# A change to a kernel

A Trainium2 kernel in raw Bass. Each change is traced through the code before it is run; then its result is given, and at the end why.

## The inputs

From the reference program:

~~~python
D_MODEL = 1024
BATCH = 1
SEQ = 1024
DEPTH = 1
DEC_BATCH = 8
DEC_SEQ = 16
PAST_LEN = 256
CHUNK = 64
EPS = 1e-6
NEG_INF = -1e30
N_HEADS_A = 8
N_KV_A = 2
GROUP_A = N_HEADS_A // N_KV_A
HEAD_DIM_A = 64
WINDOW = 128
WIN_CHUNKS = WINDOW // CHUNK
BAND = (WIN_CHUNKS + 1) * CHUNK
N_HEADS_B = 4
DK_B = 128
DV_B = 256
Q_A = N_HEADS_A * HEAD_DIM_A
KV_A = N_KV_A * HEAD_DIM_A
Q_B = N_HEADS_B * DK_B
V_B = N_HEADS_B * DV_B
D_IN = Q_A + 2 * KV_A + 2 * Q_B + 2 * V_B + 2 * D_MODEL
SPLITS = (Q_A,
          Q_A + KV_A,
          Q_A + 2 * KV_A,
          Q_A + 2 * KV_A + Q_B,
          Q_A + 2 * KV_A + 2 * Q_B,
          Q_A + 2 * KV_A + 2 * Q_B + V_B,
          Q_A + 2 * KV_A + 2 * Q_B + 2 * V_B)
N_KEYS = 128
N_EXPERTS = N_KEYS * N_KEYS
PEER_HEADS = 8
PEER_QDIM = 256
PEER_HALF = PEER_QDIM // 2
PEER_TOPK = 16
PEER_BLOCK = 128
kernel_name = 'streaming_swa_retention_peer_step'
_drawn_inputs = setup_inputs
def setup_inputs(seed: int = 0) -> dict:
    key = jax.random.key(seed)
    ks = jax.random.split(key, 20)
    f32 = jnp.float32
    def nrm(k, shape, scale):
        return jax.random.normal(k, shape, f32) * scale
    return {
        'x_prompt': nrm(ks[0], (BATCH, SEQ, D_MODEL), 1.0),
        'x_sample': nrm(ks[1], (DEC_BATCH, DEC_SEQ, D_MODEL), 1.0),
        'cache_swa_k': nrm(ks[2], (DEPTH, DEC_BATCH, WINDOW, N_KV_A, HEAD_DIM_A), 1.0),
        'cache_swa_v': nrm(ks[3], (DEPTH, DEC_BATCH, WINDOW, N_KV_A, HEAD_DIM_A), 1.0),
        'state_ret': nrm(ks[4], (DEPTH, DEC_BATCH, N_HEADS_B, DK_B, DV_B), 0.5),
        'norm_mix': 1.0 + nrm(ks[5], (DEPTH, D_MODEL), 0.01),
        'w_in': nrm(ks[6], (DEPTH, D_MODEL, D_IN), D_MODEL ** -0.5),
        'b_gate': nrm(ks[7], (DEPTH, 2 * D_MODEL), 0.02),
        'attn_sinks': nrm(ks[8], (DEPTH, N_HEADS_A), 0.5),
        'w_branch_a': nrm(ks[9], (DEPTH, Q_A, D_MODEL), Q_A ** -0.5),
        'w_branch_b': nrm(ks[10], (DEPTH, V_B, D_MODEL), V_B ** -0.5),
        'w_out': nrm(ks[11], (DEPTH, D_MODEL, D_MODEL), D_MODEL ** -0.5),
        'norm_ffn': 1.0 + nrm(ks[12], (DEPTH, D_MODEL), 0.01),
        'peer_w_q': nrm(ks[13], (DEPTH, D_MODEL, PEER_HEADS * PEER_QDIM), D_MODEL ** -0.5),
        'peer_sub_k1': nrm(ks[14], (DEPTH, N_KEYS, PEER_HALF), PEER_HALF ** -0.5),
        'peer_sub_k2': nrm(ks[15], (DEPTH, N_KEYS, PEER_HALF), PEER_HALF ** -0.5),
        'peer_u': nrm(ks[16], (DEPTH, N_EXPERTS, D_MODEL), D_MODEL ** -0.5),
        'peer_v': nrm(ks[17], (DEPTH, N_EXPERTS, D_MODEL), PEER_HEADS ** -0.5),
        'norm_final': 1.0 + nrm(ks[18], (D_MODEL,), 0.01),
    }
def setup_inputs(seed=0):
    import zlib
    import numpy as np
    out = dict(_drawn_inputs(seed))
    spreads = {}
    factors = {'norm_mix': 3.317,
     'b_gate': 5.9,
     'attn_sinks': 33.064,
     'norm_ffn': 12.088,
     'norm_final': 33.398}
    for name, (base, spread) in spreads.items():
        noise = np.random.default_rng([zlib.crc32(name.encode()), seed]).standard_normal(out[name].shape)
        drawn = base * np.exp(spread * noise) if base else spread * noise
        out[name] = jnp.asarray(drawn.astype(out[name].dtype))
    for name, factor in factors.items():
        out[name] = (out[name] * factor).astype(out[name].dtype)
    return out
~~~

## The kernel

This version passes the check below. Parts that the changes do not touch are left out, as marked.

~~~python
import math
from contextlib import ExitStack
import concourse.bass as bass
import numpy as np
from concourse import mybir
P = 128
D = 1024
KT = D // P
SEQ, DEC_B, DEC_S = 1024, 8, 16
NB = 1 + SEQ // P
CHUNK, WINDOW, EPS, NEG = 64, 128, 1e-6, -1e30
HA, KV, GRP, HD = 8, 2, 4, 64
HB, DK, DV = 4, 128, 256
QA, KA, VA, QB, KB, VB, RG, GA, GB, D_IN = (0, 512, 640, 768, 1280, 1792, 2816, 3840, 4864, 5888)
WT = 16
WC = D_IN // WT
# ... lines 17 to 27 left out
def shape_tables():
# ... lines 29 to 39 left out
    intra = np.stack([np.where(n >= m, np.exp((n - m) * g), 0.0) for g in lg], 1) * DK ** -0.5
    same = (m // DEC_S) == (n // DEC_S)
    intra_s = intra * same[:, None, :]
    into = np.exp((np.arange(P) + 1.0)[None, :] * lg[:, None])
    into_s = np.exp((np.arange(P) % DEC_S + 1.0)[None, :] * lg[:, None])
    out = np.exp((P - 1.0 - np.arange(P))[:, None] * lg[None, :]) * DK ** -0.5
    out_s = np.exp((DEC_S - 1.0 - np.arange(P) % DEC_S)[:, None] * lg[None, :]) * DK ** -0.5
    out_s = out_s[:, None, :] * (np.arange(P)[:, None, None] // DEC_S == np.arange(DEC_B)[None, :, None])
    t = {
        "ident": np.eye(P), "alibi": alibi, "alibi_s": alibi_s, "intra": intra, "intra_s": intra_s,
# ... lines 50 to 53 left out
class Steps:
    def __init__(self, eng, sem, base=0):
        self.eng, self.sem, self.base, self.n = eng, sem, base, 0
    def did(self, ins):
        ins.then_inc(self.sem, 1)
        self.n += 1
    def settle(self):
        self.eng.wait_ge(self.sem, self.base + self.n)
DVE_B = 2
DVE_C = 15
STEPS_C = 1 + (NB - 1) * DVE_B
def trunk_kernel(nc, t, o):
    V, S, G, T = nc.vector, nc.scalar, nc.gpsimd, nc.tensor
    ctx = ExitStack()
    with ctx:
        def sb(stack, name, shape, dt=f32):
            return stack.enter_context(nc.sbuf_tensor(name, shape, dt))
        def sem(name):
            return ctx.enter_context(nc.semaphore(name))
        def dram(name, shape, dt=f32):
            return nc.dram_tensor(name, shape, dt, kind="Internal").ap()
        z_d = dram("z_d", (NB * P, D_IN))
# ... lines 76 to 79 left out
        ps = ctx.enter_context(nc.psum_tensor("ps", [P, 8, 512], f32))
        ident = sb(ctx, "ident", [P, P])
        s_const = sem("s_const")
        def bank(b, n=1):
            return ps[:, b:b + n, :].rearrange("p b n -> p (b n)")
        def rows(ap, blk):
            return ap[bass.ds(blk * P, P), :] if not isinstance(blk, int) else ap[blk * P:(blk + 1) * P, :]
# ... lines 87 to 96 left out
        Z = sb(first, "Z0", [P, D_IN])
        with ExitStack() as a:
# ... lines 99 to 103 left out
            with nc.Block() as block:
                @block.sync
                def _(sp):
                    sp.dma_start(gm[:], t["norm_mix"]).then_inc(s_g, 16)
                    sp.dma_start(xg0[:], t["x_t"][:, 0:P].rearrange("(k p) n -> p k n", p=P)).then_inc(s_xt, 16)
                    for p in range(WT // 2):
                        if p == 1:
                            sp.dma_start(xn[:], t["x"].rearrange("(b p) d -> p b d", p=P)).then_inc(s_x, 16)
                            sp.dma_start(ident[:], t["ident"]).then_inc(s_const, 16)
# ... lines 113 to 117 left out
                def _(act):
# ... lines 119 to 126 left out
                    for n in range(WT):
                        act.wait_ge(s_mm, n + 1)
                        S.activation(Z[:, n * WC:(n + 1) * WC], ps[:, n % AB, 0:WC], ACT.Copy, scale=rstd[:, 0:1]).then_inc(s_zact, 1)
                @block.vector
                def _(v):
                    v.wait_ge(s_g, 16)
                    v.wait_ge(s_xt, 16)
                    for k in range(KT):
                        V.tensor_scalar(xg0[:, k, :], xg0[:, k, :], gm[:, k:k + 1], None, ALU.mult).then_inc(s_xg, 1)
                    v.wait_ge(s_ssq, NB)
                    V.tensor_scalar(ssq[:], ssq[:], 1.0 / D, EPS, ALU.mult, ALU.add).then_inc(s_ms, 1)
# ... lines 138 to 140 left out
                def _(pe):
                    pe.wait_ge(s_xg, KT)
                    for n in range(WT):
                        p = n // 2
                        if n % 2 == 0:
                            pe.wait_ge(s_w[p % 2], 16 * (p // 2 + 1))
                        if n >= AB:
                            pe.wait_ge(s_zact, n - AB + 1)
                        for k in range(KT):
                            mm = T.matmul(ps[:, n % AB, 0:WC], xg0[:, k, :], w0[:, p % 2, n % 2, k, :],
                                          start=(k == 0), stop=(k == KT - 1))
                        mm.then_inc(s_mm, 1)
        names = ("z1 z2 xld t1 qkv scores sm_s sm_m sm_mx sm_neg sm_d es exp den rden prob pt ptc oat "
                 "oatc st atm ro rok kvp stn stats var rs rstd yn silu ysil yt ytc ga gates ya mixa "
                 "mixb mix mixt mixtc wo x1 ssq2 ms2 sq2 r2 h2 x1st h2st keep kdec").split()
        s = {n: sem("b_" + n) for n in names}
        s_bw, s_bt, s_cache, s_stl, s_sto = sem("b_weights"), sem("b_tables"), sem("b_cache"), sem("b_state_in"), sem("b_state_out")
        s_copy, s_samp, s_wb, s_fin = sem("b_cache_copy"), sem("b_sample_tables"), sem("b_wb_wo"), sem("b_final_rows")
        s_zero, s_qm, s_kdm, s_sread, s_supd, s_smm = sem("b_zero"), sem("b_qm"), sem("b_kdm"), sem("b_sread"), sem("b_supd"), sem("b_smm")
        s_vstep, s_qbd, s_tab = sem("b_dve_step"), sem("b_qbd"), sem("b_prompt_tables")
        def block_buffers(b_, tag):
            return [sb(b_, n + tag, [P] + shape) for n, shape in (
# ... lines 163 to 165 left out
                ("qbT", [HB, P]), ("kbT", [HB, P]), ("atm", [HB, P]), ("oaT", [GRP, P]), ("yn", [HB, DV]), ("yT", [KT, P]),
                ("bg", [2 * D]), ("gf", [D]), ("wa", [4, D]), ("sink", [HA]), ("mx", [HA]), ("ngm", [HA]), ("es", [HA]),
                ("rs", [HA]), ("stats", [HB, 6]), ("mv", [HB, 2]), ("sdv", [HB]), ("sm2", [4]))]
        with first as b_:
            X, Pr, PT, qbT, kbT, atm, oaT, yn, yT, bg, gf, wa, sink, mx, ngm, es, rs, stats, mv, sdv, sm2 = block_buffers(b_, "_s")
            sink_s = sb(b_, "sink_col", [P, 1])
            with ExitStack() as keys:
                kcT = sb(keys, "kcT", [P, DEC_B, WINDOW + DEC_S])
            HO = sb(b_, "HO_s", [P, D])
            sb(b_, "keys_rest", [P, DEC_B * (WINDOW + DEC_S) - D])
            vc = sb(b_, "vc", [P, DEC_B, P])
            vn = sb(b_, "vn", [DEC_S, DEC_B, P])
            qbd = sb(b_, "qbd", [P, DEC_B, P])
            alibi_s = sb(b_, "alibi_s", [P, WINDOW + DEC_S])
            intra_s = sb(b_, "intra_s", [P, HB, P])
            into_s = sb(b_, "into_s", [P, HB, P])
            out_s = sb(b_, "out_s", [P, DEC_B, HB])
            st_s = sb(b_, "st_s", [P, HB, DEC_B, DV])
            wb = sb(b_, "wb_s", [P, KT, D])
            with ExitStack() as masked:
# ... lines 186 to 197 stand in the diff
                g.wait_ge(s["x1"], blk + 1)
                g.sem_inc(s_pool, 1)
                g.dma_start(rows(x1_d, blk), X[:]).then_inc(s["x1st"], 16)
# ... lines 201 to 211 stand in the diff
                for k in range(KT):
                    mm = T.transpose(ps[:, 4 + k // 4, (k % 4) * P:(k % 4 + 1) * P], z(RG + P * k, P), ident[:])
                mm.then_inc(s["yt"], 1)
            def pe_branches(pe, blk):
                pe.wait_ge(s["ytc"], blk + 1)
                pe.wait_ge(s["oatc"], blk + 1)
                for n in range(2):
                    for k in range(4):
                        T.matmul(bank(4 + n), oaT[:, k, :], wa[:, k, n * 512:(n + 1) * 512], start=(k == 0), stop=(k == 3))
                for n in range(2):
                    for k in range(KT):
                        mm = T.matmul(bank(6 + n), yT[:, k, :], wb[:, k, n * 512:(n + 1) * 512], start=(k == 0), stop=(k == KT - 1))
                mm.then_inc(s["ya"], 1)
            def pe_mix_transposes(pe, blk):
                pe.wait_ge(s["mix"], blk + 1)
                for k in range(KT):
                    mm = T.transpose(ps[:, 4 + k // 4, (k % 4) * P:(k % 4 + 1) * P], z(GA + P * k, P), ident[:])
                mm.then_inc(s["mixt"], 1)
            def pe_output(pe, blk):
                pe.wait_ge(s["mixtc"], blk + 1)
                for n in range(2):
                    for k in range(KT):
                        mm = T.matmul(bank(6 + n), yT[:, k, :], wo[:, k, n * 512:(n + 1) * 512], start=(k == 0), stop=(k == KT - 1))
                mm.then_inc(s["wo"], 1)
            def pe_scores_b(pe, blk):
                for h in range(HB):
                    mm = T.matmul(ps[:, 6, h * P:(h + 1) * P], kbT[:, h, :], qbT[:, h, :], start=True, stop=True)
                mm.then_inc(s["st"], 1)
            def act_exps(act, blk, width):
                act.wait_ge(s["sm_d"], blk + 1)
                S.activation(es[:], es[:], ACT.Exp).then_inc(s["es"], 1)
                for h in range(HA):
                    e = S.activation(Pr[:, h, 0:width], Pr[:, h, 0:width], ACT.Exp, bias=ngm[:, h:h + 1], accum_out=rs[:, h:h + 1])
                e.then_inc(s["exp"], 1)
            def act_gate(act, blk):
                act.wait_ge(s["z2"], 16 * blk + 16)
                S.activation(z(RG, D), z(RG, D), ACT.Silu).then_inc(s["silu"], 1)
            def act_sigmoids(act, blk):
                act.wait_ge(s["ga"], blk + 1)
                S.activation(z(GA, 2 * D), z(GA, 2 * D), ACT.Sigmoid).then_inc(s["gates"], 1)
# ... lines 252 to 254 left out
            def act_mix(act, blk):
                act.wait_ge(s["mixt"], blk + 1)
# ... lines 257 to 260 left out
            def act_norm2(act, blk):
                act.wait_ge(s["x1"], blk + 1)
# ... lines 263 to 265 left out
            def dve_softmax(v, blk, width, sinks, step):
                pr = Pr[:, :, 0:width]
                v.wait_ge(s["sm_s"], blk + 1)
                V.tensor_reduce(mx[:], pr, op=ALU.max, axis=AX.X).then_inc(s["sm_m"], 1)
                v.wait_ge(s["sm_m"], blk + 1)
                V.tensor_tensor(mx[:], mx[:], sinks, ALU.max).then_inc(s["sm_mx"], 1)
                v.wait_ge(s["sm_mx"], blk + 1)
                V.tensor_scalar(ngm[:], mx[:], -1.0, None, ALU.mult).then_inc(s["sm_neg"], 1)
                V.tensor_tensor(es[:], sinks, mx[:], ALU.subtract).then_inc(s["sm_d"], 1)
            def dve_probs(v, blk, width):
                pr = Pr[:, :, 0:width]
                v.wait_ge(s["exp"], blk + 1)
                V.tensor_tensor(rs[:], rs[:], es[:], ALU.add).then_inc(s["den"], 1)
                v.wait_ge(s["den"], blk + 1)
                V.reciprocal(rs[:], rs[:]).then_inc(s["rden"], 1)
                v.wait_ge(s["rden"], blk + 1)
                V.tensor_tensor(pr, pr, rs[:].unsqueeze(2).to_broadcast([P, HA, width]), ALU.mult).then_inc(s["prob"], 1)
            def dve_retention_norm(v, blk, b0, step):
                v.wait_ge(s["ro"], blk + 1)
                for h in range(HB):
                    q = V.bn_stats(stats[:, h, :], ps[:, b0 + h // 2, (h % 2) * DV:(h % 2 + 1) * DV])
                step.did(q)
                step.settle()
# ... lines 289 to 297 left out
                for h in range(HB):
                    q = V.tensor_scalar(yn[:, h, :], ps[:, b0 + h // 2, (h % 2) * DV:(h % 2 + 1) * DV],
                                        mv[:, h, 0:1], sdv[:, h:h + 1], ALU.subtract, ALU.mult)
                q.then_inc(s["yn"], 1)
            def dve_gate(v, blk):
                v.wait_ge(s["yn"], blk + 1)
                v.wait_ge(s["silu"], blk + 1)
                V.tensor_tensor(z(RG, D), z(RG, D), yn[:].rearrange("p h n -> p (h n)"), ALU.mult).then_inc(s["ysil"], 1)
                V.tensor_tensor(z(GA, 2 * D), z(GA, 2 * D), bg[:], ALU.add).then_inc(s["ga"], 1)
            def dve_merge(v, blk):
                v.wait_ge(s["gates"], blk + 1)
                v.wait_ge(s["ya"], blk + 1)
                V.tensor_tensor(z(GA, D), z(GA, D), bank(4, 2), ALU.mult).then_inc(s["mixa"], 1)
                V.tensor_tensor(z(GB, D), z(GB, D), bank(6, 2), ALU.mult).then_inc(s["mixb"], 1)
                v.wait_ge(s["mixb"], blk + 1)
                V.tensor_tensor(z(GA, D), z(GA, D), z(GB, D), ALU.add).then_inc(s["mix"], 1)
            def dve_residual(v, blk):
                v.wait_ge(s["wo"], blk + 1)
                v.wait_ge(s["xld"], 16 * blk + 16)
                V.tensor_tensor(X[:], X[:], bank(6, 2), ALU.add).then_inc(s["x1"], 1)
            def dve_norm2(v, blk):
                v.wait_ge(s["ssq2"], blk + 1)
                V.tensor_scalar(sm2[:, 1:2], sm2[:, 0:1], 1.0 / D, EPS, ALU.mult, ALU.add).then_inc(s["ms2"], 1)
# ... lines 321 to 323 left out
                V.scalar_tensor_tensor(HO[:], X[:], sm2[:, 3:4], gf[:], ALU.mult, ALU.mult).then_inc(s["h2"], 1)
            with nc.Block() as block:
                @block.sync
                def _(sp):
                    sp.sem_inc(s["z1"], 16)
                    sp.sem_inc(s["z2"], 16)
                    sp.dma_start(z_d[0:P, KA:QB], z(KA, QB - KA)).then_inc(s_kv, 16)
# ... lines 331 to 337 left out
                    for h in range(HB):
                        sp.dma_start(st_s[:, h], t["state"].rearrange("(b h p) v -> h p b v", h=HB, p=DK)[h]).then_inc(s_stl, 16)
                    sp.wait_ge(s_kv, 16)
                    sp.dma_start(vn[:], z_d[0:P, VA:VA + P].rearrange("(b n) c -> n b c", n=DEC_S)).then_inc(s_cache, 16)
# ... lines 342 to 345 left out
                    for src, dst, lo in ((t["cache_k"], o["kc"], KA), (t["cache_v"], o["vc"], VA)):
                        r = dst.rearrange("(b w) c -> b w c", w=WINDOW)
                        sp.dma_start(r[:, 0:WINDOW - DEC_S], src.rearrange("(b w) c -> b w c", w=WINDOW)[:, DEC_S:]).then_inc(s_copy, 16)
                        sp.dma_start(r[:, WINDOW - DEC_S:], z_d[0:P, lo:lo + P].rearrange("(b n) c -> b n c", n=DEC_S)).then_inc(s_copy, 16)
# ... lines 350 to 352 left out
                    for h in range(HB):
                        sp.wait_ge(s_supd, h + 1)
                        sp.dma_start(o["ss"].rearrange("(b h p) v -> h p b v", h=HB, p=DK)[h], st_s[:, h]).then_inc(s_sto, 16)
# ... lines 356 to 364 left out
                def _(pe):
                    pe.wait_ge(s_const, 16)
                    pe_transposes(pe, 0)
                    pe.wait_ge(s_qbd, 1)
                    pe.wait_ge(s["qkv"], 2)
                    for b in range(DEC_B):
                        mm = T.matmul(ps[:, 4 + b // 2, (b % 2) * 144:(b % 2) * 144 + 144], qbd[:, b, :], kcT[:, b, :], start=True, stop=True)
                    mm.then_inc(s["scores"], 1)
                    pe.wait_ge(s["prob"], 1)
                    for b in range(DEC_B):
                        T.transpose(ps[:, b // 4, (b % 4) * P:(b % 4 + 1) * P], Pr[:, b, 0:P], ident[:])
                    for b in range(DEC_B):
                        mm = T.transpose(ps[0:DEC_S, 2 + b // 4, (b % 4) * P:(b % 4 + 1) * P], Pr[:, b, P:P + DEC_S], ident[:])
                    mm.then_inc(s["pt"], 1)
                    pe.wait_ge(s["ptc"], 2)
                    for b in range(DEC_B):
                        for kv in range(KV):
                            d = ps[HD * kv:HD * kv + HD, 4, :].rearrange("p (j t) -> p j t", j=GRP)[:, :, b * DEC_S:(b + 1) * DEC_S]
                            T.matmul(d, vc[:, b, HD * kv:HD * kv + HD], PT[:, b, 0, HD * kv:HD * kv + HD], start=True, stop=False)
                            mm = T.matmul(d, vn[:, b, HD * kv:HD * kv + HD], PT[0:DEC_S, b, 1, HD * kv:HD * kv + HD], start=False, stop=True)
                    mm.then_inc(s["oat"], 1)
                    pe.wait_ge(s["sm_s"], 1)
                    pe_scores_b(pe, 0)
                    pe.wait_ge(s["atm"], 1)
                    pe.wait_ge(s_qm, 1)
                    pe.wait_ge(s_stl, 16 * HB)
                    for h in range(HB):
                        d = ps[:, 6 + h // 2, (h % 2) * DV:(h % 2 + 1) * DV]
                        mm = T.matmul(d, atm[:, h, :], z(VB + h * DV, DV), start=True, stop=False)
                        for b in range(DEC_B):
                            mm = T.matmul(d, qm[:, h, b, :], st_s[:, h, b, :], start=False, stop=(b == DEC_B - 1))
                    mm.then_inc(s["ro"], 1)
                    pe.wait_ge(s_kdm, 1)
                    for h in range(HB):
                        if h == 1:
                            pe_gated_transposes(pe, 0)
# ... lines 401 to 405 left out
                        for b in range(DEC_B):
                            mm = T.matmul(ps[:, b // 2, (b % 2) * DV:(b % 2 + 1) * DV], kdm[:, b, h, :], z(VB + h * DV, DV), start=True, stop=True)
# ... lines 408 to 412 left out
                def _(act):
                    act_gate(act, 0)
                    act.wait_ge(s["t1"], 1)
                    act.wait_ge(s_cache, 48)
                    S.activation(kcT[:, :, WINDOW:], ps[:, 3, 0:P].rearrange("p (b n) -> p b n", b=DEC_B), ACT.Copy).then_inc(s["qkv"], 1)
                    S.activation(kbT[:].rearrange("p h n -> p (h n)"), bank(2), ACT.Copy).then_inc(s["qkv"], 1)
                    act_exps(act, 0, WINDOW + DEC_S)
                    act.wait_ge(s["pt"], 1)
                    S.activation(PT[:, :, 0, :], bank(0, 2).rearrange("p (b n) -> p b n", b=DEC_B), ACT.Copy).then_inc(s["ptc"], 1)
# ... lines 422 to 427 left out
                def _(v):
# ... lines 429 to 431 left out
                    v.wait_ge(s["t1"], 1)
# ... lines 433 to 439 left out
                    V.tensor_tensor(diag, bank(1).rearrange("p (h b n) -> p h b n", h=HB, b=DEC_B),
                                    into_s[:].rearrange("p h (b n) -> p h b n", b=DEC_B), ALU.mult).then_inc(s_qm, 1)
                    v.wait_ge(s["z1"], 16)
# ... lines 443 to 446 left out
                    v.wait_ge(s["scores"], 1)
# ... lines 448 to 451 left out
                    q.then_inc(s["sm_s"], 1)
                    dve_softmax(v, 0, 144, sink_s[:].to_broadcast([P, DEC_B]), None)
                    dve_probs(v, 0, 144)
                    v.wait_ge(s["pt"], 1)
                    V.tensor_copy(PT[0:DEC_S, :, 1, :], ps[0:DEC_S, 2:4, :].rearrange("p c (b n) -> p (c b) n", n=P)).then_inc(s["ptc"], 1)
                    v.wait_ge(s["oat"], 1)
                    V.tensor_copy(oaT[:].rearrange("p j n -> p (j n)"), bank(4)).then_inc(s["oatc"], 1)
                    v.wait_ge(s["st"], 1)
                    V.tensor_tensor(atm[:].rearrange("p h n -> p (h n)"), bank(6), intra_s[:].rearrange("p h n -> p (h n)"), ALU.mult).then_inc(s["atm"], 1)
                    dve_retention_norm(v, 0, 6, Steps(v, s_vstep))
                    dve_gate(v, 0)
                    for h in range(HB):
                        v.wait_ge(s_smm, h + 1)
                        V.scalar_tensor_tensor(st_s[:, h].rearrange("p b n -> p (b n)"), st_s[:, h].rearrange("p b n -> p (b n)"),
                                               math.exp(DEC_S * LOG_DECAY[h]), bank(0, 4), ALU.mult, ALU.add).then_inc(s_supd, 1)
# ... lines 467 to 470 left out
        d = {n: sem("d_" + n) for n in "x1 nf freed gelu act wgt accz y ssq ms sq r yo yst ixl ixd pool gtc".split()}
# ... lines 472 to 564 left out
        def dve_keys(part, v, blk, step):
# ... lines 566 to 583 left out
            elif part == 2:
                dve_replace(VV, SC, 16, step)
            elif part == 4:
                dve_places(II, VV, SC, 8, 16).then_inc(c["scc"], 1)
            elif part == 5:
                step.did(V.tensor_copy(IF[:], II[:]))
# ... lines 590 to 592 left out
            elif part in (6, 9):
                dve_maxima(BV, CA, 0 if part == 6 else 8, PH, step)
            elif part == 7:
                step.did(dve_places(BP, BV, CA, 0, PH))
            elif part == 8:
                dve_replace(BV, CA, PH, step)
# ... lines 599 to 608 left out
            elif part in (12, 15):
                step.did(V.tensor_tensor(oh, AF[:, (part - 12) // 3, :].unsqueeze(2).to_broadcast([P, NK, TOPK]),
                                         io[:].unsqueeze(1).to_broadcast([P, NK, TOPK]), ALU.is_equal))
            elif part in (13, 16):
                step.did(V.tensor_tensor(oh4, oh4, IF[:, (part - 13) // 3::2, :].unsqueeze(2).to_broadcast([P, PH, TOPK, TOPK]), ALU.mult))
            elif part in (14, 17):
                step.did(V.tensor_reduce(I12[:, (part - 14) // 3, :], oh, op=ALU.add, axis=AX.X))
            elif part == 18:
                V.scalar_tensor_tensor(I12[:, 0, :], I12[:, 0, :], float(NKEY), I12[:, 1, :], ALU.mult, ALU.add).then_inc(c["idxf"], 1)
                v.wait_ge(c["idxf"], blk + 1)
                V.tensor_copy(IX[:], I12[:, 0, :]).then_inc(c["idx"], 1)
            elif part == 19:
# ... lines 621 to 625 left out
                V.tensor_tensor(GT[:], GT[:], GS[:].unsqueeze(2).to_broadcast([P, PH, TOPK]), ALU.mult).then_inc(c["gate"], 1)
# ... lines 627 to 637 left out
        def dve_experts(v, blk, more):
            if more:
                step = Steps(v, s_vstep, STEPS_C + DVE_C * (blk + 1))
            v.wait_ge(c["hcp"], blk + 1)
            v.wait_ge(d["gtc"], blk + 2)
            for n in range(2 * NK):
                kind, grp = ORDER[n // UG]
                k = grp * UG + n % UG
                if more and n % (UG // 2) == 0:
                    part = n // (UG // 2) - FIRST_PART
                    if 0 <= part < PARTS:
                        dve_keys(part, v, blk + 1, step)
                if kind == "v" and n % UG == 0:
                    cols = slice(grp * UG, (grp + 1) * UG)
                    v.wait_ge(d["gelu"], PH * blk + grp + 1)
                    V.tensor_tensor(WG[:, cols], GE[:, cols], GD[:, cols], ALU.mult).then_inc(d["wgt"], 1)
# ... lines 654 to 660 left out
                if kind == "u":
                    V.tensor_tensor_reduce(out=row, in0=row, in1=H2[:], scale=1.0, scalar=0.0, op0=ALU.mult,
# ... lines 663 to 666 left out
                elif k < 2:
                    V.tensor_scalar(ACC[:, k], row, WG[:, k:k + 1], None, ALU.mult).then_inc(d["freed"], 1)
                else:
                    v.wait_ge(d["freed"], 2 * NK * blk + RING + n - 1)
                    V.scalar_tensor_tensor(ACC[:, k % 2], row, WG[:, k:k + 1], ACC[:, k % 2], ALU.mult, ALU.add).then_inc(d["freed"], 1)
# ... lines 672 to 676 left out
            v.wait_ge(d["x1"], 16 * blk + 16)
            V.tensor_tensor(ACC[:, 0], ACC[:, 0], X1[:], ALU.add).then_inc(d["y"], 1)
            v.wait_ge(d["ssq"], blk + 1)
            V.tensor_scalar(m4[:, 1:2], m4[:, 0:1], 1.0 / D, EPS, ALU.mult, ALU.add).then_inc(d["ms"], 1)
# ... lines 681 to 683 left out
            V.scalar_tensor_tensor(X1[:], ACC[:, 0], m4[:, 3:4], nf[:], ALU.mult, ALU.mult).then_inc(d["yo"], 1)
        with ExitStack() as m:
# ... lines 686 to 698 left out
            z_t = z_d[P:, :].rearrange("(b p) c -> p b c", p=P)
            GATES_AT, GELU_AT = 16, [24 + 11 * g for g in range(PH)]
            with nc.Block() as block:
                @block.sync
                def _(sp):
                    sp.dma_start(H[:], rows(h2_d, 0)).then_inc(c["hld"], 16)
# ... lines 705 to 710 left out
                    for lo, hi in ((1, 4), (4, WT // 2)):
                        with sp.Fori(lo, hi) as i:
# ... lines 713 to 716 left out
                        if lo == 1:
                            sp.wait_ge(c["sc"], 1)
                            sp.dma_start(X1[:], rows(x1_d, 0)).then_inc(d["x1"], 16)
                    sp.wait_ge(d["yo"], 1)
                    sp.dma_start(rows(o["y"], 0), X1[:]).then_inc(d["yst"], 16)
                    sp.wait_ge(d["yst"], 16)
                @block.tensor
                def _(pe):
# ... lines 725 to 728 left out
                    with pe.Fori(0, WT // 2) as i:
                        for n in range(2 * PB):
# ... lines 731 to 734 left out
                            for k in range(KT):
                                mm = T.matmul(ps[:, n % AB, 0:WC], xg[:, k, b * P:(b + 1) * P], w[:, p, k, :],
# ... lines 737 to 739 left out
                def _(act):
# ... lines 741 to 744 left out
                    for n in range(WT * PB):
# ... lines 746 to 753 left out
                        S.activation(zo[:, tile % 2, b, :], ps[:, n % AB, 0:WC], ACT.Copy, scale=rstd[:, b + 1:b + 2]).then_inc(s_zact, 1)
# ... lines 755 to 761 left out
                def _(v):
# ... lines 763 to 766 left out
                    for k in range(KT):
                        V.tensor_scalar(xg[:, k, :], xg[:, k, :], gm[:, k:k + 1], None, ALU.mult).then_inc(s_xg, 1)
                    v.wait_ge(s_cw, 16 * (KT + 3))
                    v.wait_ge(d["nf"], 16)
                    step = Steps(v, s_vstep, 1)
                    for part in range(PARTS):
                        dve_keys(part, v, 0, step)
                    assert step.n == DVE_C, step.n
                    dve_hand_over(v, 0)
                    dve_hand_over_places(v, 0)
                    dve_hand_over_last_places(v)
                    dve_experts(v, 0, False)
                @block.gpsimd
# ... lines 780 to 786 stand in the diff
            kaT = sb(b_, "kaT", [P, 2, P])
            va = sb(b_, "va", [P, 2, P])
            qdT = sb(b_, "qdT", [P, HB, P])
            alibi = sb(b_, "alibi", [P, HA, 2 * P])
            alibi_c = sb(b_, "alibi_c", [P, HA, P])
            intra = sb(b_, "intra", [P, HB, P])
            into = sb(b_, "into", [P, HB, P])
            outd = sb(b_, "outd", [P, HB])
            kdec = sb(b_, "kdec", [P, HB, DK])
# ... lines 796 to 803 stand in the diff
                        mm = T.matmul(ps[:, 2 * kv + j // 2, (j % 2) * 256:(j % 2 + 1) * 256], qaT[HD * kv:HD * kv + HD, j, :],
# ... lines 805 to 812 stand in the diff
                pe.wait_ge(s["prob"], blk + 1)
                for n in range(2 * HA):
                    mm = T.transpose(ps[:, n // 4, (n % 4) * P:(n % 4 + 1) * P], Pr[:, n // 2, (n % 2) * P:(n % 2 + 1) * P], ident[:])
                mm.then_inc(s["pt"], 1)
                if merge:
                    pe_mix_transposes(pe, blk - 1)
                pe.wait_ge(s["ptc"], 2 * blk + 2)
                for kv in range(KV):
                    for j in range(GRP):
                        for c in range(2):
                            mm = T.matmul(ps[HD * kv:HD * kv + HD, 0, j * P:(j + 1) * P], va[:, c, HD * kv:HD * kv + HD],
                                          PT[:, GRP * kv + j, c, :], start=(c == 0), stop=(c == 1))
                mm.then_inc(s["oat"], 1)
# ... lines 826 to 843 stand in the diff
                S.activation(qaT[:].rearrange("p h n -> p (h n)"), bank(0), ACT.Copy)
                S.activation(kbT[:].rearrange("p h n -> p (h n)"), bank(2), ACT.Copy).then_inc(s["qkv"], 1)
                if merge:
                    act_gated(act, blk - 1)
                act_exps(act, blk, 2 * P)
                if merge:
                    act_sigmoids(act, blk - 1)
                act.wait_ge(s["pt"], blk + 1)
                S.activation(PT[:, 0:4].rearrange("p h c n -> p (h c n)"), bank(0, 2), ACT.Copy).then_inc(s["ptc"], 1)
                if merge:
                    act_mix(act, blk - 1)
# ... lines 855 to 869 stand in the diff
                V.tensor_copy(kaT[:, 1], ps[:, 3, 0:P]).then_inc(s["qkv"], 1)
                v.wait_ge(s["scores"], blk + 1)
                sc = ps[:, 0:4, :].rearrange("p b (h n) -> p (b h) n", h=2)
                V.scalar_tensor_tensor(Pr[:, :, P:], sc[:, :, P:], HD ** -0.5, alibi[:, :, P:], ALU.mult, ALU.add)
                V.scalar_tensor_tensor(Pr[:, :, 0:P], sc[:, :, 0:P], HD ** -0.5, alibi_c[:], ALU.mult, ALU.add).then_inc(s["sm_s"], 1)
                v.wait_ge(s["st"], blk + 1)
# ... lines 876 to 885 stand in the diff
                V.tensor_copy(va[:, 0], va[:, 1])
                V.tensor_copy(alibi_c[:], alibi[:, :, 0:P]).then_inc(s["keep"], 1)
                dve_retention_norm(v, blk, 2, step)
                if merge:
                    dve_residual(v, blk - 1)
                v.wait_ge(s["kvp"], blk)
                for h in range(HB):
                    q = V.scalar_tensor_tensor(st[:, h, :], st[:, h, :], math.exp(P * LOG_DECAY[h]),
                                               ps[:, 4 + h // 2, (h % 2) * DV:(h % 2 + 1) * DV], ALU.mult, ALU.add)
                q.then_inc(s["stn"], 1)
                if merge:
                    dve_norm2(v, blk - 1)
                assert step.n == DVE_B, step.n
# ... lines 899 to 905 stand in the diff
                    sp.dma_start(intra[:].rearrange("p h n -> p (h n)"), t["intra"]).then_inc(s_tab, 16)
                    sp.dma_start(sink[:], t["sinks"].to_broadcast([P, HA])).then_inc(s_tab, 16)
                    sp.dma_start(bg[:], t["b_gate"].to_broadcast([P, 2 * D])).then_inc(s_tab, 16)
                    sp.dma_start(gf[:], t["norm_ffn"].to_broadcast([P, D])).then_inc(s_tab, 16)
                    load_gates(sp, 1)
                    sp.dma_start(wa[:], t["w_branch_a"].rearrange("(k p) n -> p k n", p=P)).then_inc(s_wb, 16)
                    sp.dma_start(wb[:], t["w_branch_b"].rearrange("(k p) n -> p k n", p=P)).then_inc(s_wb, 16)
# ... lines 913 to 924 stand in the diff
                    sp.wait_ge(s_copy, 16 * 6)
                @block.gpsimd
                def _(g):
                    load_rows(g, 1)
                    with g.Fori(2, NB) as blk:
# ... lines 930 to 933 left out
                        g.sem_inc(s_pool, 1)
                        load_rows(g, blk)
                    store_block(g, NB - 1)
                    g.wait_ge(s["x1st"], 16 * NB)
# ... lines 938 to 956 stand in the diff
                    act_mix(act, NB - 1)
                    act_norm2(act, NB - 1)
                @block.vector
                def _(v):
                    V.memset(kaT[:, 0], 0.0)
                    V.memset(va[:, 0], 0.0)
# ... lines 963 to 971 stand in the diff
                    dve_norm2(v, NB - 1)
        with ExitStack() as m:
            kt, io, H, hT, SC, VV, II, IF, CA, BV, BP, AU, AF, I12, IX, GT, GS, IXD, GD, DOT, GE, WG, nf, m4 = search_buffers(m, "_p")
            wq = sb(m, "wq", [P, KT, PH * 256])
# ... lines 976 to 981 left out
            with nc.Block() as block:
                @block.sync
                def _(sp):
                    sp.dma_start(H[:], rows(h2_d, 1)).then_inc(c["hld"], 16)
                    load_search(sp)
                    sp.dma_start(nf[:], t["norm_final"].to_broadcast([P, D])).then_inc(d["nf"], 16)
                    sp.dma_start(X1[:], rows(x1_d, 1)).then_inc(d["x1"], 16)
                    with sp.Fori(2, NB) as blk:
                        sp.wait_ge(c["ht"], blk)
                        sp.wait_ge(c["hcp"], blk)
                        sp.dma_start(H[:], rows(h2_d, blk)).then_inc(c["hld"], 16)
                        sp.wait_ge(d["yo"], blk)
                        sp.dma_start(rows(o["y"], blk - 1), X1[:]).then_inc(d["yst"], 16)
                        sp.wait_ge(d["yst"], 16 * blk)
                        sp.dma_start(X1[:], rows(x1_d, blk)).then_inc(d["x1"], 16)
                    sp.wait_ge(d["yo"], NB)
                    sp.dma_start(rows(o["y"], NB - 1), X1[:]).then_inc(d["yst"], 16)
                    sp.wait_ge(d["yst"], 16 * NB)
                @block.tensor
                def _(pe):
                    pe.wait_ge(s_cw, 32 * (KT + 3))
                    with pe.Fori(1, NB) as blk:
                        pe_keys(pe, blk)
                @block.scalar
                def _(act):
# ... lines 1007 to 1009 left out
                    with act.Fori(1, NB - 1) as blk:
# ... lines 1011 to 1023 left out
                def _(v):
                    v.wait_ge(s_cw, 32 * (KT + 3))
                    v.wait_ge(d["nf"], 32)
                    step = Steps(v, s_vstep, STEPS_C + DVE_C)
                    for part in range(PARTS):
                        dve_keys(part, v, 1, step)
                    assert step.n == DVE_C, step.n
# ... lines 1031 to 1033 left out
                    with v.Fori(1, NB - 1) as blk:
# ... lines 1035 to 1037 left out
                def _(g):
                    with g.Fori(1, NB) as blk:
                        pool_gathers(g, blk)
def kernel(**inputs):
# ... lines 1042 to 1045 left out
    pair = [h for j in range(GRP) for h in (j, GRP + j)]
    w_in = i["w_in"][0]
    w_in = np.concatenate([w_in[:, :HA * HD].reshape(D, HA, HD)[:, pair].reshape(D, HA * HD), w_in[:, HA * HD:]], 1)
    sinks = i["attn_sinks"][0]
    a = {
        "x": x, "x_t": x.T,
        "w_in": w_in.reshape(KT, P, WT, WC).transpose(2, 1, 0, 3).reshape(WT * P, KT * WC),
        "norm_mix": i["norm_mix"][0].reshape(KT, P).T,
        "b_gate": i["b_gate"], "norm_ffn": i["norm_ffn"], "norm_final": i["norm_final"].reshape(1, D),
        "sinks": sinks.reshape(1, HA), "sinks_rows": np.repeat(sinks, DEC_S).reshape(P, 1),
        "cache_kt": i["cache_swa_k"].reshape(DEC_B * WINDOW, P).T,
        "cache_k": i["cache_swa_k"].reshape(DEC_B * WINDOW, P), "cache_v": i["cache_swa_v"].reshape(DEC_B * WINDOW, P),
        "state": i["state_ret"].reshape(DEC_B * HB * DK, DV),
        "w_branch_a": i["w_branch_a"][0].reshape(HA, HD, D)[pair].reshape(HA * HD, D),
        "w_branch_b": i["w_branch_b"][0], "w_out": i["w_out"][0],
        "peer_w_q": i["peer_w_q"][0], "sub_k1t": i["peer_sub_k1"][0].T, "sub_k2t": i["peer_sub_k2"][0].T,
        "peer_u": i["peer_u"][0], "peer_v": i["peer_v"][0],
    } | shape_tables()
    outs = {"y": (NB * P, D), "kp": (WINDOW, P), "vp": (WINDOW, P), "sp": (HB * DK, DV),
            "kc": (DEC_B * WINDOW, P), "vc": (DEC_B * WINDOW, P), "ss": (DEC_B * HB * DK, DV)}
# ... lines 1066 to 1075 left out
    return (g["y"][P:].reshape(1, SEQ, D), g["y"][:P].reshape(DEC_B, DEC_S, D),
            g["kp"].reshape(1, 1, WINDOW, KV, HD), g["vp"].reshape(1, 1, WINDOW, KV, HD), g["sp"].reshape(1, 1, HB, DK, DV),
            g["kc"].reshape(1, DEC_B, WINDOW, KV, HD), g["vc"].reshape(1, DEC_B, WINDOW, KV, HD), g["ss"].reshape(1, DEC_B, HB, DK, DV))
~~~

## The check

Each version is built for the chip and then run in the instruction-level simulator with its race detector on. The run must end, and the outputs must be finite and agree with the reference within bounds. A version can fail by a data race, a semaphore race, a deadlock, NaN or inf, wrong values, a read of memory that it has not written, or a refusal by the build. The simulator fills memory that was never written with NaN and refuses most reads of bytes that still belong to an earlier tile.

## Change 1, to the kernel above

~~~diff
--- before.py
+++ after.py
@@ -186,12 +186,13 @@
                 qm = sb(masked, "qm", [P, HB, DEC_B, P])
                 kdm = sb(masked, "kdm", [P, DEC_B, HB, DK])
             wo = sb(b_, "wo_s", [P, KT, D])
-            def z(lo, n):
-                return Z[:, lo:lo + n]
-            def load_mixers(sp, blk):
-                sp.dma_start(Z[:, 0:RG], rows(z_d[:, 0:RG], blk)).then_inc(s["z1"], 16)
+            mixers, gates = [Z[:, 0:RG]], Z[:, RG:]
+            def z(lo, n, half=0):
+                return mixers[half][:, lo:lo + n] if lo < RG else gates[:, lo - RG:lo - RG + n]
+            def load_mixers(sp, blk, half):
+                sp.dma_start(mixers[half], rows(z_d[:, 0:RG], blk)).then_inc(s["z1"], 16)
             def load_gates(sp, blk):
-                sp.dma_start(Z[:, RG:], rows(z_d[:, RG:], blk)).then_inc(s["z2"], 16)
+                sp.dma_start(gates, rows(z_d[:, RG:], blk)).then_inc(s["z2"], 16)
             def load_rows(sp, blk):
                 sp.dma_start(X[:], rows(t["x"], blk)).then_inc(s["xld"], 16)
             def store_block(g, blk):
@@ -201,11 +202,11 @@
                 g.wait_ge(s["h2"], blk + 1)
                 g.sem_inc(s_pool, 1)
                 g.dma_start(rows(h2_d, blk), HO[:]).then_inc(s["h2st"], 16)
-            def pe_transposes(pe, blk):
+            def pe_transposes(pe, blk, half=0):
                 pe.wait_ge(s["z1"], 16 * blk + 16)
                 for n, lo in enumerate([QA + P * j for j in range(4)] + [QB + P * j for j in range(4)]
                                        + [KB + P * j for j in range(4)] + [KA]):
-                    mm = T.transpose(ps[:, n // 4, (n % 4) * P:(n % 4 + 1) * P], z(lo, P), ident[:])
+                    mm = T.transpose(ps[:, n // 4, (n % 4) * P:(n % 4 + 1) * P], z(lo, P, half), ident[:])
                 mm.then_inc(s["t1"], 1)
             def pe_gated_transposes(pe, blk):
                 pe.wait_ge(s["ysil"], blk + 1)
@@ -780,7 +781,8 @@
                 def _(g):
                     pool_gathers(g, 0)
         with ExitStack() as b_:
-            Z = sb(b_, "Z", [P, D_IN])
+            mixers = [sb(b_, f"mixers{i}", [P, RG])[:] for i in range(2)]
+            gates = sb(b_, "gates", [P, D_IN - RG])[:]
             X, Pr, PT, qbT, kbT, atm, oaT, yn, yT, bg, gf, wa, sink, mx, ngm, es, rs, stats, mv, sdv, sm2 = block_buffers(b_, "_p")
             HO = sb(b_, "HO", [P, D])
             qaT = sb(b_, "qaT", [P, GRP, P])
@@ -796,8 +798,10 @@
             st = sb(b_, "st", [P, HB, DV])
             wb = sb(b_, "wb", [P, KT, D])
             wo = sb(b_, "wo", [P, KT, D])
-            def pe_block(pe, blk, merge):
-                pe_transposes(pe, blk)
+            def pe_block(pe, blk, half, merge):
+                pe_transposes(pe, blk, half)
+                if merge:
+                    pe_gated_transposes(pe, blk - 1)
                 pe.wait_ge(s["qkv"], 2 * blk + 2)
                 for kv in range(KV):
                     for j in range(GRP):
@@ -805,8 +809,6 @@
                                       kaT[HD * kv:HD * kv + HD, :, :].rearrange("p s n -> p (s n)"), start=True, stop=True)
                 mm.then_inc(s["scores"], 1)
                 pe_scores_b(pe, blk)
-                if merge:
-                    pe_gated_transposes(pe, blk - 1)
                 pe.wait_ge(s["atm"], blk + 1)
                 if merge:
                     pe_branches(pe, blk - 1)
@@ -826,18 +828,16 @@
                 pe.wait_ge(s["stn"], blk)
                 for h in range(HB):
                     d = ps[:, 2 + h // 2, (h % 2) * DV:(h % 2 + 1) * DV]
-                    T.matmul(d, atm[:, h, :], z(VB + h * DV, DV), start=True, stop=False)
+                    T.matmul(d, atm[:, h, :], z(VB + h * DV, DV, half), start=True, stop=False)
                     mm = T.matmul(d, qdT[:, h, :], st[:, h, :], start=False, stop=True)
                 mm.then_inc(s["ro"], 1)
                 if merge:
                     pe_output(pe, blk - 1)
                 for h in range(HB):
-                    mm = T.matmul(ps[:, 4 + h // 2, (h % 2) * DV:(h % 2 + 1) * DV], kdec[:, h, :], z(VB + h * DV, DV), start=True, stop=True)
+                    mm = T.matmul(ps[:, 4 + h // 2, (h % 2) * DV:(h % 2 + 1) * DV], kdec[:, h, :], z(VB + h * DV, DV, half), start=True, stop=True)
                 mm.then_inc(s["kvp"], 1)
-                pe.wait_ge(s["x1"], blk)
                 pe.wait_ge(s["yn"], blk + 1)
-                pe.wait_ge(s["stn"], blk + 1)
-            def act_block(act, blk, merge):
+            def act_block(act, blk, half, merge):
                 if merge:
                     act_gate(act, blk - 1)
                 act.wait_ge(s["t1"], blk + 1)
@@ -855,15 +855,15 @@
                 act_deviation(act, blk)
                 if merge:
                     act_norm2(act, blk - 1)
-            def dve_block(v, blk, merge):
+            def dve_block(v, blk, half, merge):
                 step = Steps(v, s_vstep, 1 + DVE_C + (blk - 1) * DVE_B)
                 if merge:
                     dve_gate(v, blk - 1)
                 v.wait_ge(s["z1"], 16 * blk + 16)
                 for h in range(HB):
-                    q = V.tensor_scalar(kdec[:, h, :], z(KB + h * DK, DK), outd[:, h:h + 1], None, ALU.mult)
+                    q = V.tensor_scalar(kdec[:, h, :], z(KB + h * DK, DK, half), outd[:, h:h + 1], None, ALU.mult)
                 q.then_inc(s["kdec"], 1)
-                step.did(V.tensor_copy(va[:, 1], z(VA, P)))
+                step.did(V.tensor_copy(va[:, 1], z(VA, P, half)))
                 v.wait_ge(s["t1"], blk + 1)
                 V.tensor_tensor(qdT[:].rearrange("p h n -> p (h n)"), bank(1), into[:].rearrange("p h n -> p (h n)"), ALU.mult)
                 V.tensor_copy(qbT[:].rearrange("p h n -> p (h n)"), bank(1))
@@ -876,10 +876,10 @@
                 V.tensor_tensor(atm[:].rearrange("p h n -> p (h n)"), bank(6), intra[:].rearrange("p h n -> p (h n)"), ALU.mult).then_inc(s["atm"], 1)
                 dve_softmax(v, blk, 2 * P, sink[:], step)
                 dve_probs(v, blk, 2 * P)
+                if merge:
+                    dve_merge(v, blk - 1)
                 v.wait_ge(s["pt"], blk + 1)
                 V.tensor_copy(PT[:, 4:8].rearrange("p h c n -> p (h c n)"), bank(2, 2)).then_inc(s["ptc"], 1)
-                if merge:
-                    dve_merge(v, blk - 1)
                 v.wait_ge(s["oat"], blk + 1)
                 V.tensor_copy(oaT[:].rearrange("p j n -> p (j n)"), bank(0)).then_inc(s["oatc"], 1)
                 V.tensor_copy(kaT[:, 0], kaT[:, 1])
@@ -899,7 +899,7 @@
             with nc.Block() as block:
                 @block.sync
                 def _(sp):
-                    load_mixers(sp, 1)
+                    load_mixers(sp, 1, 1)
                     sp.dma_start(outd[:], t["out_dec"]).then_inc(s_tab, 16)
                     sp.dma_start(into[:].rearrange("p h n -> p (h n)"), t["into"]).then_inc(s_tab, 16)
                     sp.dma_start(alibi[:].rearrange("p h n -> p (h n)"), t["alibi"]).then_inc(s_tab, 16)
@@ -913,12 +913,17 @@
                     sp.dma_start(wo[:], t["w_out"].rearrange("(k p) n -> p k n", p=P)).then_inc(s_wb, 16)
                     for src, dst in ((KA, o["kp"]), (VA, o["vp"])):
                         sp.dma_start(dst, z_d[(NB - 1) * P:, src:src + P]).then_inc(s_copy, 16)
-                    with sp.Fori(2, NB) as blk:
-                        sp.wait_ge(s["keep"], blk)
-                        sp.wait_ge(s["stn"], blk)
-                        load_mixers(sp, blk)
-                        sp.wait_ge(s["mixt"], blk)
-                        load_gates(sp, blk)
+                    load_mixers(sp, 2, 0)
+                    with sp.Fori(1, NB // 2) as pair:
+                        for half in range(2):
+                            blk = 2 * pair + half
+                            sp.wait_ge(s["mixt"], blk)
+                            load_gates(sp, blk)
+                            sp.wait_ge(s["keep"], blk)
+                            sp.wait_ge(s["stn"], blk)
+                            load_mixers(sp, blk + 1, 1 - half)
+                    sp.wait_ge(s["mixt"], NB - 1)
+                    load_gates(sp, NB - 1)
                     sp.wait_ge(s["stn"], NB)
                     sp.dma_start(o["sp"].rearrange("(h p) v -> p h v", p=DK), st[:]).then_inc(s_sto, 16)
                     sp.wait_ge(s_sto, 16 * HB + 16)
@@ -938,19 +943,23 @@
                     g.wait_ge(s["h2st"], 16 * NB)
                 @block.tensor
                 def _(pe):
-                    pe_block(pe, 1, False)
+                    pe_block(pe, 1, 1, False)
                     pe.wait_ge(s_wb, 16 * 5)
-                    with pe.Fori(2, NB) as blk:
-                        pe_block(pe, blk, True)
+                    with pe.Fori(1, NB // 2) as pair:
+                        for half in range(2):
+                            pe_block(pe, 2 * pair + half, half, True)
+                    pe_block(pe, NB - 1, 0, True)
                     pe_gated_transposes(pe, NB - 1)
                     pe_branches(pe, NB - 1)
                     pe_mix_transposes(pe, NB - 1)
                     pe_output(pe, NB - 1)
                 @block.scalar
                 def _(act):
-                    act_block(act, 1, False)
-                    with act.Fori(2, NB) as blk:
-                        act_block(act, blk, True)
+                    act_block(act, 1, 1, False)
+                    with act.Fori(1, NB // 2) as pair:
+                        for half in range(2):
+                            act_block(act, 2 * pair + half, half, True)
+                    act_block(act, NB - 1, 0, True)
                     act_gate(act, NB - 1)
                     act_gated(act, NB - 1)
                     act_sigmoids(act, NB - 1)
@@ -963,9 +972,11 @@
                     V.memset(alibi_c[:], NEG).then_inc(s["keep"], 1)
                     V.memset(st[:], 0.0).then_inc(s["stn"], 1)
                     v.wait_ge(s_tab, 16 * 7)
-                    dve_block(v, 1, False)
-                    with v.Fori(2, NB) as blk:
-                        dve_block(v, blk, True)
+                    dve_block(v, 1, 1, False)
+                    with v.Fori(1, NB // 2) as pair:
+                        for half in range(2):
+                            dve_block(v, 2 * pair + half, half, True)
+                    dve_block(v, NB - 1, 0, True)
                     dve_gate(v, NB - 1)
                     dve_merge(v, NB - 1)
                     dve_residual(v, NB - 1)
~~~

### Trace

1. The diff, in order:
 - `Z` views become `mixers[half]` (columns 0 to 2815) and `gates` (the rest); `z`, `load_mixers` and `load_gates` follow, on `s["z1"]` and `s["z2"]`.
 - `pe_transposes` takes `half`.
 - The prompt phase allocates two `mixers` and one `gates` in place of `Z`.
 - `pe_gated_transposes` (banks 4, 5) moves ahead of the scores. The PE waits on `x1` and `stn` at block end go; `yn` stays.
 - `act_block` and `dve_block` take `half`; `kdec` and `va` read `z(..., half)`.
 - `dve_merge` moves ahead of the `pt` wait.
 - Sync issues `load_mixers(sp, 1, 1)`, later `load_mixers(sp, 2, 0)`, then a pair loop and a tail.
 - PE, Scalar and Vector loops become pair loops plus a peeled block 8.

2. Names and indices. `z` reads `mixers` and `gates` late, so block 0 sees the one-element list and the prompt block sees the new pair. Block 0 calls use half 0. `z(KA, QB - KA)` covers 512 to 1279, inside 2816; `z(GA, 2 * D)` becomes gates columns 1024 to 3071 of 3072. Every slice stays inside its tensor.

3. Space. The growth is 2816 fp32, or 11264 bytes. The named prompt buffers, taking `X`, `Pr`, `PT` as 1024, 2048 and 2048 elements from their uses, come to about 49750 fp32, roughly 194.3 KiB, plus `ident` at 0.5 KiB. The Trainium skill's SBUF page gives about 208 KiB usable. More than 5 KiB remains.

4. Loop trips, NB = 9. Pair 1 gives blocks 2 and 3, pair 2 gives 4 and 5, pair 3 gives 6 and 7; block 8 is peeled with half 0. Block 1 uses half 1. Sync loads mixers 1 to half 1, 2 to half 0, then `blk + 1` = 3 to 8 into `1 - half` = 1, 0, 1, 0, 1, 0. Each block finds its own half.

5. Does the load of mixers 3 overwrite half 1 under block 1? It waits `keep >= 2` and `stn >= 2`. The memsets give 1 each and block 1 gives the second. `stn` follows `v.wait_ge(s["kvp"], blk)`, hence PE's last `z(VB...)` read, and DVE's `kdec` and `va` reads precede it. At blk 7 the same waits at 7 cover block 6's half 0 before mixers 8. Closed.

6. Gates. `load_gates(sp, blk)` waits `mixt >= blk`. Block 0 contributes 1, and `pe_block(blk)` adds the transpose for blk-1, giving blk. The tail waits 8, given in block 8. GB was read before `mix`, and PE's transposes of GA carry `mixt`. No overwrite.

7. Do the removed PE waits open a PSUM hazard? In block 3, `pe_gated_transposes(pe, 2)` writes banks 4, 5, last read by DVE's `stn` update of block 2. It waits `ysil >= 3`, issued by `dve_gate(v, 2)` after that update on the strict FIFO Vector queue. `pe_scores_b` writes bank 6 after the same wait, and `dve_residual` also precedes it in the DVE stream. Banks 2, 3 keep the `yn` wait before the next `pe_transposes`. In block 2, block 1's `stn` is ahead of `ysil` in the same manner. These hold through one later DVE increment.

8. Deadlock from the moves? PE in block 2 needs `ysil` 2: DVE `dve_gate` needs `yn` and `silu`; Scalar's `act_gate` needs `z2` 32, from `load_gates(sp, 1)`. None needs PE's scores. `dve_merge` now needs `ya` and `gates`; PE issues `pe_branches` after `atm` and before its `prob` wait, and Scalar issues the sigmoids before its `pt` wait. PE's mix transposes then need `mix`, already on its way. No cycle.

9. Does `s["z1"]` distinguish its increments? It stands at 16 after block 0. The prompt sync block issues `load_mixers(sp, 1, 1)`, then table, gate and weight loads and two copies, then `load_mixers(sp, 2, 0)`. Between the two there is no `wait_ge` on sync; the printed lines of that stretch are complete. Both DMAs add 16 to `s["z1"]`, unordered with respect to each other.

10. Block 1 waits `pe.wait_ge(s["z1"], 16 * blk + 16)`, that is 32, and DVE waits 32 as well. With both loads possibly in flight the total can reach 32 from, say, 10 increments of load 1 and 6 of load 2. The skill's DMA page says exactly this: two DMAs in flight sharing one semaphore let the wait pass before the first has landed, and completion is not FIFO per issuing engine. `mixers1` could then be read partly unwritten.

11. Did the old order have it? There `load_mixers(sp, 2)` sat behind `keep >= 2` and `stn >= 2`, both after block 1's `z1` waits, so only one z1 load was ever open. The priming load loses that gate. Later loads are safe: mixers 3 waits `mixt >= 2`, which PE raises only after its `z1 >= 48` wait in block 2, so loads 1 and 2 have landed in full by then. The flaw is confined to the first pair, yet present on every run's ordering graph.

12. Weighing. Buffers, loop counts, PSUM ordering and space trace clean. The open fault is the wait for 32 on `s["z1"]`, which increments of two unordered DMAs can meet. A detector of semaphore races should name it at block 1. The data race on `mixers1` is its consequence; in timing the first load probably lands first, so wrong values are less likely. The forecast is a semaphore race.

Verdict before the run: it fails with a semaphore race (chance of passing: 9 in 100).

### Result

The version failed with a semaphore race.

~~~text
SemaphoreRace: PE (I-3360) waits for semaphore $117 b_z1 >= 32, which can be met by SP (I-3244) (incremented it to 32) and also by SP (I-3258) (incremented it to 48): on hardware the wait may pass after either.
~~~

## Trying a fix

Steps 9 to 11 found it: in the message, SP's I-3244 (to 32) is `load_mixers(sp, 1, 1)` and I-3258 (to 48) is `load_mixers(sp, 2, 0)`. The second load must start only after the first's full count; a sync wait for 32 supplies that.

~~~diff
--- before.py
+++ after.py
@@ -914,4 +914,5 @@
                     for src, dst in ((KA, o["kp"]), (VA, o["vp"])):
                         sp.dma_start(dst, z_d[(NB - 1) * P:, src:src + P]).then_inc(s_copy, 16)
+                    sp.wait_ge(s["z1"], 32)
                     load_mixers(sp, 2, 0)
                     with sp.Fori(1, NB // 2) as pair:
~~~

The semaphore stands at 16, so 32 needs all of load 1, and load 2's increments then follow those that PE and Vector count. Load 3 already waits for `mixt` 2, behind PE's wait for 48. Load 1 is issued earlier on sync and waits for nothing in this block, so no deadlock arises, and space is unchanged. The remaining risk is a PSUM or buffer race from the moved lines, hidden until now. Chance of passing: 86 in 100.

The patched version passed the check.

The run confirms that sync's wait for 32 ends the semaphore race; the patched version was not run on a chip. It cures the fault: load 2's increments now follow load 1's full count. It gives up the overlap of those two loads and keeps the rest of the change. The cause's "must start only after" holds while both loads add to `s["z1"]` and block 1 waits for 32. Repeating the old loop's `keep` and `stn` waits there would order them too, but would lose the early load of block 2.

## Why change 1 failed

The rule comes from the message and the Trainium skill's DMA page: increments of two DMAs in flight on one semaphore mix, so a wait may pass before the first has landed. Before the change, the `keep` and `stn` waits at 2 held the second load behind block 1. A chip is therefore at risk too (not run).

The trace in hindsight. The forecast was right, for the right cause. Steps 9 and 10 decided it, and step 11 correctly named the gate that had protected the wait.

Step 2 has a false number: with `KA` = 512 and `QB` = 768, `z(KA, QB - KA)` covers columns 512 to 767, not 512 to 1279. Its conclusion that the slice stays inside 2816 still holds, and the forecast did not rest on it. With the trace's sizes for `X`, `Pr` and `PT`, whose lines are left out, the space sum recounts to 49748 fp32, which agrees with "about 49750". Step 12's "in timing the first load probably lands first" is a guess that no run on a chip tests. The patched version keeps the moved transposes and merge and the removed PE waits, so within the simulator the conclusions of steps 7 and 8 stand. The data race on `mixers1`, named as a consequence, goes with the added wait.

To carry over. When a prefetch moves a second DMA ahead of the waits that used to hold it back, check whether it shares a semaphore with a load still in flight, and whether a consumer's threshold can be reached by increments of both.
